# A change to a kernel

A Trainium2 kernel in raw Bass. Each change is traced through the code before it is run; then its result is given, and at the end why.

## The inputs

From the reference program:

~~~python
D_MODEL = 1024
BATCH = 1
SEQ = 512
DEPTH = 2
CHUNK = 64
N_MIXERS = 2
RWKV_HEAD = 64
RWKV_HEADS = D_MODEL // RWKV_HEAD
DECAY_LORA = 64
AAA_LORA = 64
MV_LORA = 32
GATE_LORA = 160
GN_EPS = 64e-5
CONV_WIDTH = 31
FFN_CONV_WIDTH = 3
D_FF = 2816
MEM_TOKENS = 256
XATTN_HEADS = 4
XATTN_HEAD_DIM = D_MODEL // XATTN_HEADS
NORM_EPS = 1e-6
LN_EPS = 1e-5
DEPTH_2 = 1
Q_BLOCK = 128
GLA_HEADS = 4
GLA_DK = 64
GLA_DV = 128
GLA_LOWRANK = 16
GLA_TAU = 16.0
FOX_HEADS = 8
FOX_HD = 64
CONV_W = 3
EPS = 1e-6
GLA_WIDTH = GLA_HEADS * GLA_DV
FOX_WIDTH = FOX_HEADS * FOX_HD
IN_SPLITS = (GLA_HEADS * GLA_DK, GLA_HEADS * GLA_DK, GLA_WIDTH, GLA_WIDTH, GLA_LOWRANK,
             FOX_WIDTH, FOX_WIDTH, FOX_WIDTH, FOX_HEADS, D_MODEL, D_MODEL)
IN_COLS = sum(IN_SPLITS)
IN_OFFSETS = tuple(int(v) for v in np.cumsum(IN_SPLITS)[:-1])
_drawn_inputs = setup_inputs
def setup_inputs(seed=0):
    out = dict(first_inputs(seed))
    for name, value in second_inputs(seed + 1).items():
        if name != "x":
            out[name + "_2"] = value
    return out
def setup_inputs(seed=0):
    import zlib
    import numpy as np
    out = dict(_drawn_inputs(seed))
    spreads = {}
    factors = {'mem_norm_g': 4.211,
     'norm_xattn_g': 6.365,
     'rwkv_w1': 2.908,
     'rwkv_w2': 2.832,
     'rwkv_ln_b': 3.326,
     'conv_b_in': 4.234,
     'conv_ln_b': 4.352,
     'conv_b_out': 2.736,
     'norm_mix_g_2': 3.566,
     'gla_alpha_b_2': 3.462,
     'gla_out_norm_g_2': 8.0,
     'fox_q_norm_g_2': 8.0,
     'fox_k_norm_g_2': 8.0,
     'gate_b_2': 3.801,
     'norm_ffn_g_2': 12.033,
     'conv_b_2': 16.646,
     'norm_final_g_2': 7.821}
    for name, (base, spread) in spreads.items():
        noise = np.random.default_rng([zlib.crc32(name.encode()), seed]).standard_normal(out[name].shape)
        drawn = base * np.exp(spread * noise) if base else spread * noise
        out[name] = __import__('jax').numpy.asarray(drawn.astype(out[name].dtype))
    for name, factor in factors.items():
        out[name] = (out[name] * factor).astype(out[name].dtype)
    return out
~~~

## The kernel

This version passes the check below. Parts that the changes do not touch are left out, as marked.

~~~python
from contextlib import ExitStack
import numpy as np
import concourse.bass as bass
from concourse import mybir
F32 = mybir.dt.float32
F32R = mybir.dt.float32r
ALU = mybir.AluOpType
ACT = mybir.ActivationFunctionType
AX = mybir.AxisListType
P = 128
D = 1024
KT = D // P
# ... lines 13 to 16 left out
BLOCKS = 8
SLOTS = 4
# ... lines 19 to 43 left out
MIXES = "kwagvr"
# ... lines 45 to 99 left out
        self.eng, self.sem, self.base, self.n, self.at = eng, sem, 0, 0, None
# ... lines 101 to 111 left out
class Plan:
# ... lines 113 to 118 left out
    def norm(self, stage, split=True):
        n = KT if split else 0
        self.take(stage, sq=KT, rstd=1, split=n, val=n)
    def __call__(self, stage, what):
        return self.first[stage, what]
def build_program(nc, dram):
    plan = Plan()
    plan.norm("norm0", split=False)
    plan.take("norm0", total=1)
    for m in MIXES:
        plan.take("mix" + m, split=KT, val=KT)
# ... lines 130 to 132 left out
        plan.take(stage, tile=n)
    plan.take("w2a2", full=16)
    plan.take("g2", full=6)
    plan.take("post", split=KT, val=KT)
# ... lines 137 to 139 left out
    for l in range(2):
# ... lines 141 to 157 left out
        plan.take(f"up{l}", tile=2 * FT, split=FT, val=FT, conv=2 * FT)
        plan.take(f"down{l}", tile=8, x=KT)
    plan.take("norm_h", sq=2 * KT, rstd=1, split=KT, val=KT, total=1)
# ... lines 161 to 165 left out
    plan.take("branch", tile=16, full=8, split=KT, val=KT)
# ... lines 167 to 169 left out
    plan.take("up2", tile=2 * FT, split=FT, val=FT, conv=FT)
# ... lines 171 to 173 left out
    with ctx:
# ... lines 175 to 184 left out
        def sem(name):
            return ctx.enter_context(nc.semaphore(name))
        raw = place("raw", [P, SLOTS, BLOCKS * P])
        wh = place("wh", [P, SLOTS, BLOCKS * P], F32R)
        wl = place("wl", [P, SLOTS, BLOCKS * P], F32R)
# ... lines 190 to 196 left out
        omu = place("omu", [P, 7 * KT])
# ... lines 198 to 201 left out
        sq = place("sq", [P, 2, T])
# ... lines 203 to 207 left out
        MU = {"r": 0, "w": 1, "k": 2, "v": 3, "a": 4, "g": 5}
        def x(k):
            return xt[:, k, 1:T + 1]
# ... lines 211 to 249 left out
        bonus_h, bonus_l = (at("bonus_" + n, [8, 2, T], F32R, zone + 8192 + 4096 * j) for j, n in enumerate("hl"))
        cursor[0] = zone
        keys = place("keys", [P, KT, MEM])
        vals = place("vals", [P, KT, MEM])
        vtok = place("vtok", [P, 2, D])
        cursor[0] += 4096
        smax, snegm, ssum, srec = (place("soft_" + n, [P, 4, 4]) for n in ("max", "negm", "sum", "rec"))
        cursor[0] = zone + 32768
        mem = place("mem", [P, KT, MEM])
        memh = place("memh", [P, KT, MEM], F32R)
        query = place("query", [P, KT, T])
        prob = place("prob", [P, 2, 4, MEM])
        probt = place("probt", [P, 2, 2, T])
        assert cursor[0] == yx_at
        cursor[0] = yx_at + 2048
        meml = place("meml", [P, KT, MEM], F32R)
        meml_end = cursor[0]
        headh = place("headh", [P, KT, T], F32R)
        headl = at("headl", [P, KT, T], F32R, zone + 32768)
        cursor[0] = zone
        hidh, hidl = place("hidh", [P, FT, T], F32R), place("hidl", [P, FT, T], F32R)
        cu_at = cursor[0]
        cu = place("cu", [P, 4, T + 2])
        cg, cv, sg = (place("ffn_" + n, [P, 2, T]) for n in ("cg", "cv", "sg"))
        acc_y, acc_x = (at("acc_" + n, [P, T], F32, cu_at + 8256 + 2048 * j) for j, n in enumerate("yx"))
        cursor[0] = zone + 49152
        ub = place("ub", [P, KT, T])
        glu = place("glu", [P, KT, T])
        cursor[0] = meml_end
        gp = place("gp", [P, KT, T + CONVW - 1])
        diag = [place("diag1", [P, PETAPS, P])]
        cursor[0] = zone + 24576
        cursor[0] += 4096
        diag.insert(0, place("diag0", [P, PETAPS, P]))
        assert cursor[0] <= zone + 32768
        cursor[0] = zone
        gqk = place("gqk", [P, 4, T])
        gv, fv = place("gv", [P, 4, T]), place("fv", [P, 4, T])
        fq, fk = place("fq", [P, 4, T]), place("fk", [P, 4, T])
        gr = place("gr", [P, 4, T])
        gate_a, gate_b = place("gate_a", [P, KT, T]), place("gate_b", [P, KT, T])
        small = place("small", [P, T])
        gvt, fvt = place("gvt", [P, 4, T]), place("fvt", [P, 4, T])
        ket_at = cursor[0]
        ket = place("ket", [P, 4, 256])
        hyb_at = cursor[0]
        hyb = place("hyb", [P, CONST_COLS["c_hybrid"]])
        w2g = place("w2g", [P, 256])
        gdec = place("gdec", [P, 2, NCH])
        fmax, fneg, fsum, frec = (place("fox_" + n, [P, 8, 4]) for n in ("max", "neg", "sum", "rec"))
        assert cursor[0] <= nc.sbuf_usable_end
        over = zone + 8192
        ls, le = at("ls", [P, 3, T], F32, over), at("le", [P, 3, T], F32, over + 6144)
        eb = at("eb", [P, 2, T], F32, over + 12288)
        enb = at("enb", [P, 2, T], F32, over + 6144)
        sct = at("sct", [P, 2, T], F32, over)
        states = at("gla_states", [P, NCH - 1, 2, P], F32, over + 4096)
        frs = at("frs", [P, 2, T], F32, over + 12288)
        fp = at("fox_p", [P, 2, 10 * P], F32, zone)
        fpt = at("fox_pt", [P, 2, 10 * P], F32, zone + 10240)
        yh, yl = at("yh", [P, KT, T], F32R, zone), at("yl", [P, KT, T], F32R, zone + 16384)
        gmask = hyb[:, T:T + P]
        hybr = at("hybr", [P, CONST_COLS["c_hybrid"]], F32R, hyb_at)
        ident_r, fmask_r = hybr[:, 0:P], hybr[:, T + P:T + 2 * P]
        cumh, cuml = (at("cum" + n, [P, T], F32R, ket_at + 2048 * j) for j, n in enumerate("hl"))
        FOX_OFF = [0, P, 3 * P, 6 * P]
# ... lines 316 to 323 stand in the diff
            return bank[6 + k % 2]
        def key_square(j):
            return sq[:, j, :] if j < 2 else tmp[:, j - 2, :] if j < 4 else kk[:, j - 4, :]
        raw_in = [sem(f"raw_in{i}") for i in range(SLOTS)]
        x_in = [sem(f"x_in{j}") for j in range(4)]
        par_in, common_in, selk_in, ccore_in, cpost_in, xagain_in = (
            sem(n) for n in ("par_in", "common_in", "selk_in", "ccore_in", "cpost_in", "xagain_in"))
        split_hi = sem("split_hi")
        split_done = sem("split_done")
        units_used = sem("units_used")
# ... lines 334 to 339 stand in the diff
        mid_split = sem("mid_split")
        x_ready = sem("x_ready")
        sum_mm, acc_ready = sem("sum_mm"), sem("acc_ready")
        dve_chain, act_chain = sem("dve_chain"), sem("act_chain")
        bsel_in, kss_ready, rn_ready, bsel_mm, kk_ready = (
            sem(n) for n in ("bsel_in", "kss_ready", "rn_ready", "bsel_mm", "kk_ready"))
        scan_ready, decay_ready = sem("scan_ready"), sem("decay_ready")
        bonus_mm, bonus_out, factor_ready = sem("bonus_mm"), sem("bonus_out"), sem("factor_ready")
        prep_done = sem("prep_done")
        core_in, core_x, core_v, core_a, core_s = ([sem(f"core_{e}{g}") for g in range(2)] for e in ("in", "x", "v", "a", "s"))
        mean_pe, var_pe, post_v, post_sq, post_ln, post_a, post_y, bonus_pe, bonus_split = (
            sem(n) for n in ("mean_pe", "var_pe", "post_v", "post_sq", "post_ln", "post_a", "post_y", "bonus_pe", "bonus_split"))
        act_held, pe_held = sem("act_held"), sem("pe_held")
        out_in = sem("out_in")
        half_mm = sem("half_mm")
        mem_in, mem_out, mem_back = sem("mem_in"), sem("mem_out"), sem("mem_back")
        vt_mm, vt_ready = sem("vt_mm"), sem("vt_ready")
        sc_mm, smax_ready, p_exp, p_ready = sem("sc_mm"), sem("smax_ready"), sem("p_exp"), sem("p_ready")
        pt_mm, pt_v, pt_a = sem("pt_mm"), sem("pt_v"), sem("pt_a")
        conv_ready, gate_ready = sem("conv_ready"), sem("gate_ready")
        diag_ready, tap_mm, tap_ready = sem("diag_ready"), sem("tap_mm"), sem("tap_ready")
        pad_ready, sig_ready, glu_ready, u_ready, mean_mm, uc_ready = (
            sem(n) for n in ("pad_ready", "sig_ready", "glu_ready", "u_ready", "mean_mm", "uc_ready"))
        gated = sem("gated")
        hyb_in, vt2_mm, vt2_ready, z_mm, z_ready, log_ready, cum_ready, eb_ready, qk_ready = (
            sem(n) for n in ("hyb_in", "vt2_mm", "vt2_ready", "z_mm", "z_ready", "log_ready", "cum_ready",
                             "eb_ready", "qk_ready"))
        ket_mm, ket_ready, kv_mm, kv_ready = (sem(n) for n in ("ket_mm", "ket_ready", "kv_mm", "kv_ready"))
        frs_ready, fox_scaled = sem("frs_ready"), sem("fox_scaled")
        gs_mm, gs_ready, go_mm, gla_scale, gla_done = (
            sem(n) for n in ("gs_mm", "gs_ready", "go_mm", "gla_scale", "gla_done"))
        fox_r, cum_hi, cum_lo = sem("fox_r"), sem("cum_hi"), sem("cum_lo")
        fs_mm, fmax_ready, f_exp, fp_ready, fpt_mm, fpt_v, fpt_a, fo_mm, fo_a = (
            sem(n) for n in ("fs_mm", "fmax_ready", "f_exp", "fp_ready", "fpt_mm", "fpt_v", "fpt_a", "fo_mm", "fo_a"))
        UC = SLOTS
        SC = 2
        def numbered(names, per=1, first=()):
            done = list(first) + [(what, c + ahead) for c in range(-1, NCH) for what, ahead in names
                                  if 0 <= c + ahead < NCH and (what, c + ahead) != ("S", NCH - 1)]
            return {step: per * (n + 1) for n, step in enumerate(done)}
        IN_AT = numbered((("M2", 1), ("M4", 1), ("M8", 1), ("T4", 1), ("S", 0), ("AM", 1), ("T32", 1), ("KM", 1)), 2)
        X_AT = numbered((("X", 0), ("U", 0), ("N", 2), ("Y", 0), ("TT", 1), ("T32", 1), ("Z", 1), ("T64", 1)), 2, [("N", 0)])
        ACT_AT = numbered((("M2", 1), ("X", 0), ("M4", 1), ("U", 0), ("M8", 1), ("Y", 0), ("TT", 1), ("AM", 1),
                           ("Z", 1), ("KM", 1), ("AN", 2)), 1, [("AN", 0)])
        DVE_AT = numbered((("M4", 1), ("M8", 1), ("T4", 1), ("S", 0), ("CC", 1), ("N", 2), ("T32", 1), ("BE", 1), ("T64", 1)),
                          1, [("N", 0)])
        POOL_AT = numbered((("WR", 0), ("WA", 2), ("SB", 1)))
        def when(table, what, i, ahead):
            if isinstance(i, int):
                return table[what, i + ahead]
            each = table[what, 4] - table[what, 3]
            return i * each + (table[what, 3] - (3 - ahead) * each)
        LOWS_FIRST = (UNIT0["g2"] + 3) // SLOTS
        assert UNIT0["g2"] < LOWS_FIRST * SLOTS <= UNIT0["g2"] + SLOTS
        block = ctx.enter_context(nc.Block())
        @block.sync
        def _(sp):
            for j in range(4):
                sp.dma_start(xt[:, 2 * j:2 * j + 2, 1:T + 1], dram["x"][:, 2 * j:2 * j + 2, :]).then_inc(x_in[j], 16)
            sp.dma_start(common[:, :], dram["c_common"]).then_inc(common_in, 16)
            sp.dma_start(par[:, :], dram["par"]).then_inc(par_in, 16)
            with sp.Fori(0, UNITS // SLOTS) as i:
                for s in range(SLOTS):
                    sp.wait_ge(split_done, i * SLOTS + s + 1)
                    sp.dma_start(raw[:, s, :], dram["weights"][i * SLOTS + s]).then_inc(raw_in[s], 16)
            for k in (0, 2, 4, 6):
                sp.wait_ge(x_ready, plan("down2", "x") + SC + KT + k + 2)
                sp.dma_start(dram["out"][:, k:k + 2, 0:HALF], xt[:, k:k + 2, 1:HALF + 1]).then_inc(out_in, 16)
            for k in (2, 6):
                sp.wait_ge(x_ready, plan("down2", "x") + SC + 2 * KT + 1 + k + 2)
# ... lines 410 to 420 stand in the diff
                        if c > 1:
                            pool.wait_ge(core_x[g], when(X_AT, "Y", i, -1))
                        pool.tensor_copy(WR[g][:, :, :, :], seqs[:, 0:4:3, i + 8 * g, :, :]).then_inc(core_s[g], 1)
                if n > 1:
                    for g in range(2):
                        pool.wait_ge(core_x[g], when(X_AT, "N", i, 1))
                        pool.tensor_copy(WA[g][:, :, :, :], seqs[:, 0:2, i + (8 * g + 2), :, :]).then_inc(core_s[g], 1)
                if n:
                    for g in range(2):
                        if c:
                            pool.wait_ge(core_in[g], when(IN_AT, "KM", i, 0))
                        for j in range(2):
                            pool.tensor_copy(WRE[g][:, :, j, :], seqs[:, 3 * j, i + (8 * g + 1), :, :])
# ... lines 434 to 440 stand in the diff
            pool.wait_ge(ccore_in, 16)
            for g in range(2):
                pool.tensor_copy(WRE[g][:, :, 2, :], ident64.rearrange("p (o t) -> p o t", o=1).to_broadcast([P, 4, CH]))
            core_stage(-1, 0, 2)
            with pool.Fori(0, NCH - 2) as i:
                core_stage(i, 2, 2)
            core_stage(NCH - 2, 2, 1)
            core_stage(NCH - 1, 2, 0)
            with pool.Fori(LOWS_FIRST, UNITS // SLOTS) as i:
                weight_lows(i)
        @block.tensor
        def _(pe):
            pe.sem_inc(units_used, UC)
            pe.sem_inc(sq_used, SC)
            pe.sem_inc(bonus_mm, SC)
            def product(out, slot, b, hi, lo, start, stop, rows=slice(0, P)):
                w_h, w_l = wh[rows, slot, b * P:(b + 1) * P], wl[rows, slot, b * P:(b + 1) * P]
                for w, m, first, last in ((w_h, hi, start, False), (w_h, lo, False, False), (w_l, hi, False, stop)):
                    for n in range(0, out.shape[1], HALF):
                        ins = pe.matmul(out[:, n:n + HALF], w, m[:, n:n + HALF], start=first and n == 0,
                                        stop=last and n + HALF >= out.shape[1])
                return ins
            def split_unit(u):
                pe.wait_ge(split_done, u + 1 + UC)
            def free_bank(t):
                pe.wait_ge(evacuated, t + 1)
            def part(stage, k):
                pe.wait_ge(lo_ready, plan(stage, "split") + k + 1 + SC)
            def dense(stage, source, hi, lo, n=T, units=None, skip=0, also=None):
                u0, t0 = UNIT0[stage] + skip, plan(stage, "tile") + skip
                with pe.Fori(0, (units or dict(STREAM)[stage]) // SLOTS) as i:
                    for s in range(SLOTS):
                        split_unit(i * SLOTS + (u0 + s))
                        free_bank(i * SLOTS + (t0 + s))
                        for k in range(KT):
                            if s == 0:
                                part(source, k)
                            mm = product(bank[(t0 + s) % 4][:, 0:n], (u0 + s) % SLOTS, k,
                                         hi[:, k, 0:n], lo[:, k, 0:n], k == 0, k == KT - 1)
                        mm.then_inc(units_used, 1)
                        if also:
                            also(i, s)
            def tile(stage, j, source, hi, lo, n=T):
                u, t = UNIT0[stage] + j, plan(stage, "tile") + j
                split_unit(u)
                free_bank(t)
                for k in range(KT):
                    part(source, k)
                    ins = product(bank[t % 4][:, 0:n], u % SLOTS, k, hi[:, k, 0:n], lo[:, k, 0:n],
                                  k == 0, k == KT - 1)
                ins.then_inc(units_used, 1)
            def norm_total(stage, n=T):
                pe.wait_ge(sq_used, plan(stage, "sq") + KT + SC)
                pe.matmul(bank[4][:, 0:n], ones, rstd[:, 0:n], start=True, stop=True).then_inc(sum_mm, 1)
            def down(stage, source, hi, lo):
                u0, t0 = UNIT0[stage], plan(stage, "tile")
                with pe.Fori(0, 2) as i:
                    for s in range(4):
                        free_bank(i * 4 + (t0 + s))
                        for k in range(FT):
                            j = 3 * s + k // BLOCKS
                            if k % BLOCKS == 0:
                                split_unit(i * 12 + (u0 + j))
                            if s == 0:
                                part(source, k)
                            mm = product(bank[(t0 + s) % 4][:, :], (u0 + j) % SLOTS, k % BLOCKS,
                                         hi[:, k, :], lo[:, k, :], k == 0, k == FT - 1)
# ... lines 508 to 521 left out
            for k in range(KT):
                part("mixk", k)
# ... lines 524 to 532 left out
            pe.wait_ge(h_ready, KT)
# ... lines 534 to 780 left out
            with pe.Fori(0, NCH - 2) as i:
# ... lines 782 to 947 left out
            def hybrid():
# ... lines 949 to 1101 left out
                with pe.Fori(0, 2) as i:
# ... lines 1103 to 1125 left out
                        if k % BLOCKS == BLOCKS - 1 or k == FT - 1:
                            mm.then_inc(units_used, 1)
                for h in range(2):
                    n = slice(h * HALF, (h + 1) * HALF)
                    free_bank(t0 + KT - 1 + h)
                    for k in range(FT):
                        u = u0 + 3 * (KT - 1) + k // BLOCKS
                        if h == 0 and k % BLOCKS == 0:
                            split_unit(u)
                        mm = product(bank[(t0 + KT - 1 + h) % 4][:, 0:HALF], u % SLOTS, k % BLOCKS, hidh[:, k, n],
                                     hidl[:, k, n], k == 0, k == FT - 1)
                        if h and k == 2:
                            pe.wait_ge(sq_used, plan("last", "sq") + KT - 1 + SC)
                            for j in range(2):
                                pe.matmul(bank[4 + j][:, 0:HALF], ones, rstd[:, j * HALF:(j + 1) * HALF], start=True,
                                          stop=False)
                        if h and k == 5:
                            last_total(0)
                    mm.then_inc(half_mm, 1)
                last_total(1)
            def last_total(h):
                pe.wait_ge(sq_ready, plan("last", "sq") + KT + h)
                pe.matmul(bank[4 + h][:, 0:HALF], ones, sq[:, 1, h * HALF:(h + 1) * HALF], start=False,
                          stop=True).then_inc(sum_mm, 1)
            memory_side()
            attention(0)
            ffn(0)
            convolution()
            attention(1)
            ffn(1)
            hybrid()
            ffn(2)
            last_down()
        @block.scalar
        def _(act):
            act.sem_inc(evacuated, UC)
            chain = Chain(act, act_chain)
            def hold():
                act.sem_inc(act_held, 1)
            def weight_high(u, i=None, per=SLOTS):
                if isinstance(i, int):
                    u, i = u + i * per, None
                    if u >= UNITS:
                        return
                s = u % SLOTS
                if i is None:
                    act.wait_ge(units_used, u + 1)
                    act.wait_ge(raw_in[s], 16 * (u // SLOTS) + 16)
                else:
                    act.wait_ge(units_used, i * per + (u + 1))
                    act.wait_ge(raw_in[s], i * (16 * (per // SLOTS)) + (16 * (u // SLOTS) + 16))
                    hold()
                act.activation(wh[:, s, :], raw[:, s, :], ACT.Identity).then_inc(split_hi, 1)
            def square(stage, source, n=T, ready=None):
                with act.Fori(0, KT // 2) as i:
                    for s in range(2):
                        if ready:
                            ready(i * 2 + s)
                        act.wait_ge(sq_used, i * 2 + (plan(stage, "sq") + s + 1))
                        hold()
                        act.activation(sq[:, s, 0:n], source(i * 2 + s), ACT.Square).then_inc(sq_ready, 1)
            def rsqrt(stage, bias, n=T):
                act.wait_ge(sq_used, plan(stage, "sq") + KT + SC)
                chain.step(act.activation(rstd[:, 0:n], bank[4][:, 0:n], ACT.Ln, bias=bias, scale=1.0 / D))
                chain.wait()
                act.activation(rstd[:, 0:n], rstd[:, 0:n], ACT.Exp, scale=-0.5).then_inc(rstd_ready, 1)
            def x_is_ready(stage):
# ... lines 1193 to 1202 stand in the diff
                for k in range(k0, k1):
# ... lines 1204 to 1211 stand in the diff
                    for s in range(2):
                        act.wait_ge(val_ready, i * 2 + (v0 + s + 1))
                        hold()
                        act.activation(to[:, i * 2 + s, 0:n], tmp[:, (g0 + s) % 2, 0:n],
                                       ACT.Identity).then_inc(hi_ready, 1)
            def bank_of(t):
                return bank[t % 4]
            def used(stage, j=0):
                act.wait_ge(units_used, UNIT0[stage] + j + 1 + UC)
            def seq_tile(stage, i, name, j):
                used(stage, i)
                act.activation(seq[name][:, 8 * (j // 4):8 * (j // 4) + 8, j % 4, :],
                               bank_of(plan(stage, "tile") + i).rearrange("p (c t) -> p c t", t=CH),
                               ACT.Identity).then_inc(evacuated, 1)
                weight_high(UNIT0[stage] + i + SLOTS)
            def key_tile(j):
                seq_tile(*K_AT[j], "k", j)
            def both_parts(h, whole, src, func):
                act.activation(h, src, func)
                act.activation(whole, src, func).then_inc(evacuated, 1)
            def deltas(stage, skip=0, count=8):
                x0 = plan(stage, "x") + skip
                with act.Fori(0, count // 4) as i:
                    for s in range(4):
                        act.wait_ge(x_ready, i * 4 + (x0 + s + 1 + SC))
                        act.sem_inc(evacuated, 1)
                        weight_high(UNIT0[stage] + skip + s + SLOTS, i)
            def deltas_normed(stage, per, norm, gain=None, h=acth):
                x0, sq0 = plan(stage, "x"), plan(norm, "sq")
                g0, v0 = plan(norm, "split"), plan(norm, "val")
                n = 2 if gain else 1
                with act.Fori(0, 2) as i:
                    for s in range(4):
                        for j in range(per - 1):
                            weight_high(UNIT0[stage] + s * per + j + SLOTS, i, 4 * per)
                        act.wait_ge(x_ready, i * 4 + (x0 + s + 1 + SC))
                        act.sem_inc(evacuated, 1)
                        act.wait_ge(val_ready, i * 4 + (v0 + s + 1))
                        hold()
                        act.activation(h[:, i * 4 + s, :], tmp[:, (g0 + s) % 2, :], ACT.Identity).then_inc(hi_ready, 1)
                        for j in range(n):
                            act.wait_ge(sq_used, i * (4 * n) + (sq0 + n * s + j + 1))
                            hold()
                            act.activation(sq[:, (n * s + j) % 2, :], x(i * 4 + s), ACT.Square,
                                           scale=pc(gain, i * 4 + s) if j else 1.0).then_inc(sq_ready, 1)
                        weight_high(UNIT0[stage] + (s + 1) * per - 1 + SLOTS, i, 4 * per)
            def last_deltas():
                u0, x0, sq0 = UNIT0["down2"], plan("down2", "x") + SC, plan("last", "sq")
                for m in range(KT - 1):
                    for u in range(u0 + 3 * m + SLOTS, u0 + 3 * m + 2 + SLOTS):
                        if u < UNITS:
                            weight_high(u)
                    act.wait_ge(x_ready, x0 + m + 1)
                    act.sem_inc(evacuated, 1)
                    act.wait_ge(sq_used, sq0 + m + 1)
                    act.activation(sq[:, m % 2, :], x(m), ACT.Square).then_inc(sq_ready, 1)
                    if u0 + 3 * m + 2 + SLOTS < UNITS:
                        weight_high(u0 + 3 * m + 2 + SLOTS)
                for h in range(2):
                    act.activation(tmp[:, 0, 0:1], b_eps, ACT.Ln)
                    n = slice(h * HALF, (h + 1) * HALF)
                    act.wait_ge(x_ready, x0 + KT + h * (KT + 1))
                    act.wait_ge(sq_used, sq0 + KT - 2 + SC)
                    act.activation(sq[:, 1, n], x(KT - 1)[:, n], ACT.Square).then_inc(sq_ready, 1)
                    act.wait_ge(sum_mm, plan("last", "total") + h + 1)
                    r_ = bank[4 + h][:, 0:HALF]
# ... lines 1278 to 1296 left out
            act.wait_ge(omu_ready, 1)
            assert plan("mixk", "split") == 0
            mix_part(0)
            mix_part(1)
# ... lines 1301 to 1361 left out
            def key_factor(k):
                act.activation(tmp[:, k % 2, :].rearrange("p (c t) -> p c t", t=CH), tile_of("a", k), ACT.Identity,
                               scale=pc("k_a", k), bias=omu[:, k + 6 * KT:k + 6 * KT + 1]).then_inc(factor_ready, 1)
# ... lines 1365 to 1426 left out
            def next_blocks(g, i, ahead):
                act.wait_ge(core_v[g], when(DVE_AT, "N", i, ahead))
# ... lines 1429 to 1432 left out
            with act.Fori(0, NCH - 2) as i:
# ... lines 1434 to 1446 left out
            g0, v0 = plan("post", "split"), plan("post", "val")
# ... lines 1448 to 1461 left out
            def post_high(k):
                act.wait_ge(val_ready, v0 + k + 1)
# ... lines 1464 to 1508 left out
            def evac(stage, to, func=ACT.Identity, n=T, count=None, skip=0, bias=None):
                u0, t0 = UNIT0[stage] + skip, plan(stage, "tile") + skip
                with act.Fori(0, (count or dict(STREAM)[stage]) // 4) as i:
# ... lines 1512 to 1523 left out
            def memory_side():
# ... lines 1525 to 1529 left out
                v0 = plan("norm_x0", "val")
# ... lines 1531 to 1533 left out
                for j in range(4, 16):
                    kv_tile(j)
                    if j < 12:
                        act.wait_ge(val_ready, v0 + j - 3)
# ... lines 1538 to 1577 left out
            def ffn(l):
                total_rms(f"norm_ffn{l}")
                up, c0 = f"up{l}", plan(f"up{l}", "conv")
                g0, v0 = plan(up, "split"), plan(up, "val")
                per = 2 if l < 2 else 1
                with act.Fori(0, FT // 2) as i:
# ... lines 1584 to 1589 left out
                    for s in range(2):
                        act.wait_ge(val_ready, i * 2 + (v0 + s + 1))
# ... lines 1592 to 1688 left out
            def hybrid():
# ... lines 1690 to 1831 left out
                g0, v0 = plan("branch", "split"), plan("branch", "val")
                for k in range(KT):
                    act.wait_ge(val_ready, v0 + k + 1)
# ... lines 1835 to 1854 left out
        def _(dve):
# ... lines 1856 to 1860 left out
            mul, add, sub = ALU.mult, ALU.add, ALU.subtract
# ... lines 1862 to 1869 left out
            def normed(stage, source, gain, h=None, l=None, n=T):
                dve.wait_ge(rstd_ready, plan(stage, "rstd") + 1)
                with dve.Fori(0, KT // 2) as i:
                    for s in range(2):
                        dve.wait_ge(lo_ready, i * 2 + (plan(stage, "split") + s + 1))
                        dve.scalar_tensor_tensor(
                            out=tmp[:, (plan(stage, "split") + s) % 2, 0:n], in0=source(i * 2 + s),
                            scalar=gain(i * 2 + s), in1=rstd[:, 0:n], op0=mul, op1=mul).then_inc(val_ready, 1)
# ... lines 1878 to 1880 left out
                dve.wait_ge(units_used, i * (4 * per) + (UNIT0[stage] + (skip + s + 1) * per + UC))
                b = bank_of(plan(stage, "tile") + skip + s)
                if bias:
                    ins = dve.scalar_tensor_tensor(out=xk, in0=b, scalar=pc(bias, i * 4 + s), in1=xk, op0=add, op1=add)
                else:
                    ins = dve.tensor_tensor(xk, xk, b, add)
                ins.then_inc(x_ready, 1)
            def residual(stage, skip=0, count=KT):
                with dve.Fori(0, count // 4) as i:
                    for s in range(4):
                        added(stage, 1, skip, i, s)
            def residual_normed(stage, per, norm, gain, acc, col=0, h=acth, l=actl, bias=None):
                x0, sq0, g0, n = plan(stage, "x"), plan(norm, "sq"), plan(norm, "split"), len(acc)
                for b in acc:
                    chain.step(dve.memset(b[:, :], 0.0))
                chain.wait()
                with dve.Fori(0, 2) as i:
                    for s in range(4):
                        k = i * 4 + s
                        xk, t_ = xt[:, k, 1:T + 1], tmp[:, (g0 + s) % 2, :]
                        added(stage, per, 0, i, s, bias)
                        dve.wait_ge(x_ready, i * 4 + (x0 + s + 1 + SC))
                        dve.wait_ge(lo_ready, i * 4 + (g0 + s + 1))
                        dve.tensor_scalar(t_, xk, pc(gain[0], k + col), pc(gain[1], k) if n == 2 else None,
                                          mul, mul if n == 2 else ALU.bypass).then_inc(val_ready, 1)
                        dve.wait_ge(hi_ready, i * 4 + (g0 + s + 1))
                        dve.tensor_tensor(l[:, k, :], t_, h[:, k, :].bitcast(F32), sub).then_inc(lo_ready, 1)
                        for j, b in enumerate(acc):
                            dve.wait_ge(sq_ready, i * (4 * n) + (sq0 + n * s + j + 1))
                            dve.wait_ge(sq_used, i * (4 * n) + (sq0 + n * (s - 1) + j + 1 + SC))
                            dve.tensor_tensor(b[:, :], b[:, :], sq[:, (n * s + j) % 2, :], add).then_inc(sq_used, 1)
            def residual_last():
                x0, sq0, t0 = plan("down2", "x"), plan("last", "sq"), plan("down2", "tile")
                chain.step(dve.memset(rstd[:, :], 0.0))
                chain.wait()
                for m in range(KT - 1):
                    added("down2", 3, m, 0, 0)
                    dve.wait_ge(sq_ready, sq0 + m + 1)
                    dve.wait_ge(sq_used, sq0 + m + SC)
                    dve.tensor_tensor(rstd[:, :], rstd[:, :], sq[:, m % 2, :], add).then_inc(sq_used, 1)
                for h in range(2):
                    n = slice(h * HALF, (h + 1) * HALF)
                    xk, r_ = x(KT - 1)[:, n], bank[4 + h][:, 0:HALF]
                    dve.wait_ge(half_mm, h + 1)
                    dve.tensor_tensor(xk, xk, bank_of(t0 + KT - 1 + h)[:, 0:HALF], add).then_inc(x_ready, 1)
                    dve.wait_ge(rstd_ready, plan("last", "rstd") + h + 1)
                    for k in range(KT):
                        xk = x(k)[:, n]
                        dve.scalar_tensor_tensor(out=xk, in0=xk, scalar=pc("norm_final_g_2", k), in1=r_, op0=mul,
                                                 op1=mul).then_inc(x_ready, 1)
            dve.memset(xt[:, :, 0:1], 0.0)
            for j, v in enumerate((EPS, LN_EPS, GN_EPS, 10 * LN2, -3 * LN2, EPS ** 2)):
                dve.memset(eps[:, j:j + 1], v)
            chain.step(dve.memset(rstd[:, :], 0.0))
            chain.wait()
            for k in range(KT):
                dve.wait_ge(sq_ready, plan("norm0", "sq") + k + 1)
                dve.wait_ge(sq_used, plan("norm0", "sq") + k + SC)
                dve.tensor_tensor(rstd[:, :], rstd[:, :], sq[:, k % 2, :], add).then_inc(sq_used, 1)
            dve.wait_ge(par_in, 16)
            dve.tensor_scalar(omu[:, 0:6 * KT], par[:, PCOL["mu"]:PCOL["mu"] + 6 * KT], -1.0, 1.0, mul, add)
            dve.tensor_scalar(omu[:, 6 * KT:7 * KT], par[:, PCOL["k_a"]:PCOL["k_a"] + KT], -1.0, 1.0,
                              mul, add).then_inc(omu_ready, 1)
            def token_norm(k):
                xk = xt[:, k, 1:T + 1]
                dve.scalar_tensor_tensor(out=xk, in0=xk, scalar=pc("norm_mix_g", k), in1=bank[3],
# ... lines 1947 to 1953 stand in the diff
            def mix_low(m):
                to, k = MIX_TO[MIXES[m // KT]], m % KT
                dve.wait_ge(hi_ready, plan("mixk", "split") + m + 1)
                dve.tensor_tensor(mixl[to][:, k, :], mixed_value(m), mixh[to][:, k, :].bitcast(F32),
                                  sub).then_inc(lo_ready, 1)
            def low_in_place(l, whole, h, stage, j=0):
                dve.wait_ge(evacuated, plan(stage, "tile") + j + 1 + UC)
                dve.tensor_tensor(l, whole, h.bitcast(F32), sub).then_inc(mid_split, 1)
            dve.wait_ge(rstd_ready, 1)
            for k in range(3):
                token_norm(k)
            mix_value(0)
            for m in range(len(MIXES) * KT):
                if m + 3 < KT:
                    token_norm(m + 3)
                if m + 1 < len(MIXES) * KT:
                    mix_value(m + 1)
                mix_low(m)
                if m == MIXES.index("v") * KT + 4:
                    low_in_place(midl[:, :], mid_all[:, :], midh[:, :], "lora_a")
            for j in range(2):
                low_in_place(gmidl[:, j, :], gmid_all[:, j, :], gmidh[:, j, :], "gate_in", j)
            def seq_tile(name, half, q):
                return seq[name][:, 8 * half:8 * half + 8, q, :]
            def chunks(ap):
                return ap.rearrange("p (c t) -> p c t", t=CH)
            def cumulate(k):
                half, q = divmod(k, 4)
                c_, W_ = cs[:, k % 4, :], seq_tile("w", half, q)
                for c in range(NCH):
                    ins = dve.tensor_tensor_scan(c_[:, c * CH:(c + 1) * CH], ones[:, 0:CH],
                                                 seq["w"][:, 8 * half + c, q, :], 0.0, mul, add)
                chain.step(ins)
                chain.wait()
                chain.step(dve.tensor_tensor(W_, chunks(c_), W_, sub))
            def scan(k):
                if k >= 4:
                    dve.wait_ge(prep_done, k - 2)
                s, (half, q) = k % 2, divmod(k, 4)
                W_, A_, K_, R_ = (seq_tile(n, half, q) for n in "wakr")
                k_ = kk[:, k % 4, :]
                dve.wait_ge(bsel_mm, k + 1)
                dve.scalar_tensor_tensor(out=chunks(k_), in0=K_, scalar=pc("k_k", k), in1=chunks(bank[4]),
                                         op0=mul, op1=mul).then_inc(kk_ready, 1)
                if k >= 4:
                    cumulate(k)
                dve.wait_ge(factor_ready, k + 1)
                dve.wait_ge(kk_ready, k + 1)
                chain.step(dve.tensor_tensor(K_, K_, chunks(tmp[:, s, :]), mul))
                dve.wait_ge(evacuated, plan("r", "tile") + k + 1 + UC)
                dve.wait_ge(bonus_mm, k + 1)
                chain.wait()
                chain.step(dve.scalar_tensor_tensor(out=chunks(sq[:, s, :]), in0=R_, scalar=pc("r_k", k),
                                                    in1=K_, op0=mul, op1=mul))
                dve.tensor_tensor(A_, chunks(k_), A_, mul).then_inc(scan_ready, 1)
            def decays(k):
                half, q = divmod(k, 4)
                W_, A_, K_, R_ = (seq_tile(n, half, q) for n in "wakr")
                dve.wait_ge(decay_ready, k + 1)
                chain.wait()
                dve.tensor_tensor(R_, R_, chunks(bank[5]), mul)
                dve.tensor_tensor(K_, K_, chunks(bank[7]), mul)
                dve.tensor_tensor(A_, A_, chunks(bank[7]), mul)
                dve.scalar_tensor_tensor(out=W_, in0=chunks(kk[:, k % 4, :]), scalar=-1.0, in1=W_,
                                         op0=mul, op1=mul)
                dve.tensor_scalar(plast[:, 8 * half:8 * half + 7, q], chunks(bank[5])[:, 0:7, CH - 1], 1.0, None,
                                  mul).then_inc(prep_done, 1)
# ... lines 2021 to 2044 left out
            def core_decays(g, i, ahead):
                dve.wait_ge(core_x[g], when(X_AT, "N", i, ahead))
# ... lines 2047 to 2126 left out
            with dve.Fori(0, NCH - 2) as i:
# ... lines 2128 to 2138 left out
            def post_value(n):
# ... lines 2140 to 2152 left out
                dve.scalar_tensor_tensor(out=chunks(tmp[:, (g0 + n) % 2, :]), in0=v_, scalar=pc("ln_b", n),
                                         in1=chunks(bank_of(plan("g2", "tile") + n)), op0=add, op1=mul).then_inc(val_ready, 1)
# ... lines 2155 to 2186 left out
            def attention(l):
                if l == 0:
# ... lines 2189 to 2193 left out
                    for k in range(KT):
                        dve.wait_ge(lo_ready, s0 + k + 1)
                        dve.scalar_tensor_tensor(out=stream_value(k), in0=x(k), scalar=pc("norm_xattn_g", k),
                                                 in1=bank[4], op0=mul, op1=mul).then_inc(val_ready, 1)
# ... lines 2198 to 2248 left out
            def ffn(l):
# ... lines 2250 to 2252 left out
                g0, v0 = plan(f"up{l}", "split"), plan(f"up{l}", "val")
                dve.wait_ge(rstd_ready, plan(f"norm_ffn{l}", "rstd") + 1)
                def scaled(i, s):
# ... lines 2256 to 2258 left out
                    else:
                        dve.wait_ge(val_ready, i * 2 + (v0 - 1 + s // 2))
# ... lines 2261 to 2264 left out
                with dve.Fori(0, FT // 2) as i:
# ... lines 2266 to 2284 left out
                    for s in range(2):
# ... lines 2286 to 2288 left out
                        dve.tensor_tensor(tmp[:, (g0 + s) % 2, :], sg[:, s, :], cv[:, s, :], mul).then_inc(val_ready, 1)
# ... lines 2290 to 2415 left out
            def hybrid():
# ... lines 2417 to 2440 left out
                with dve.Fori(0, KT) as k:
# ... lines 2442 to 2548 left out
                with dve.Fori(0, KT // 2) as i:
                    for s in range(2):
# ... lines 2551 to 2558 left out
                        dve.tensor_tensor(tmp[:, (g0 + s) % 2, :], ga, gb, add).then_inc(val_ready, 1)
                    lows("branch", yh, yl, i)
                residual_normed("out2", 1, "norm_ffn2", ["norm_ffn_g_2"], [rstd])
            def ffn2(scaled):
                t0, v0, g0 = plan("up2", "tile"), plan("up2", "val"), plan("up2", "split")
                with dve.Fori(0, FT // 2) as i:
# ... lines 2565 to 2582 left out
                    for s in range(2):
# ... lines 2584 to 2586 left out
                        dve.tensor_tensor(tmp[:, (g0 + s) % 2, :], sg[:, s, :], cu[:, 2 * s + 1, 2:T + 2],
                                          mul).then_inc(val_ready, 1)
# ... lines 2589 to 2689 left out
~~~

## The check

Each version is built for the chip and then run in the instruction-level simulator with its race detector on. The run must end, and the outputs must be finite and agree with the reference within bounds. A version can fail by a data race, a semaphore race, a deadlock, NaN or inf, wrong values, a read of memory that it has not written, or a refusal by the build. The simulator fills memory that was never written with NaN and refuses most reads of bytes that still belong to an earlier tile. The race detector takes semaphore waits and drains, with what follows from them, as order. Queue order serves between TensorE's matmuls and transposes, except in the row-tile case below; on another engine it does not order a compute instruction's write after an earlier compute instruction's read, whatever the distance. It also counts as data races, when nothing orders them, two engines on one PSUM bank and 32-partition quadrant, reads included; two matmuls from different row tiles of one tiling mode into one bank and quadrant; and two Pool instructions in which different Q7 cores both read or both write the same 16 partitions, the cores being counted from each operand's start partition. A wait on an engine's compute instruction covers its earlier compute instructions. Most reads of SBUF or PSUM bytes last written under another tensor's name are refused, padding included.

## Change 1, to the kernel above

~~~diff
--- before.py
+++ after.py
@@ -316,8 +316,10 @@
         FOX_TOFF = [0, 4 * P, 7 * P, 9 * P]
         psum = ctx.enter_context(nc.psum_tensor("psum", [P, 8, T], F32))
         bank = [psum[:, i, :] for i in range(8)]
+        def shared(m):
+            return m >= KT and m % 2 == 1
         def mixed_part(m):
-            return bank[4 + m % 2]
+            return sq[:, m // 2 % 2, :] if shared(m) else bank[4 + m % 2] if m < KT else bank[4 + m // 2 % 2]
         def mixed_value(m):
             return bank[6 + m % 2]
         def stream_value(k):
@@ -334,6 +336,7 @@
         tile_full = sem("tile_full")
         evacuated = sem("evacuated")
         omu_ready, h_ready, part_ready = sem("omu_ready"), sem("h_ready"), sem("part_ready")
+        odd_part = sem("odd_part")
         sq_ready, sq_used = sem("sq_ready"), sem("sq_used")
         rstd_ready = sem("rstd_ready")
         val_ready, hi_ready, lo_ready = sem("val_ready"), sem("hi_ready"), sem("lo_ready")
@@ -410,11 +413,18 @@
                 sp.dma_start(dram["out"][:, k:k + 2, HALF:T], xt[:, k:k + 2, HALF + 1:T + 1]).then_inc(out_in, 16)
         @block.gpsimd
         def _(pool):
+            def weight_low(i, s):
+                pool.wait_ge(split_hi, i * SLOTS + s + 1)
+                pool.tensor_tensor(wl[:, s, :], raw[:, s, :], wh[:, s, :].bitcast(F32),
+                                   ALU.subtract).then_inc(split_done, 1)
             def weight_lows(i):
                 for s in range(SLOTS):
-                    pool.wait_ge(split_hi, i * SLOTS + s + 1)
-                    pool.tensor_tensor(wl[:, s, :], raw[:, s, :], wh[:, s, :].bitcast(F32),
-                                       ALU.subtract).then_inc(split_done, 1)
+                    weight_low(i, s)
+            def mix_parts(*ms):
+                for m in ms:
+                    c = m % KT + MU[MIXES[m // KT]] * KT
+                    pool.wait_ge(val_ready, plan("mixk", "val") + m - 3)
+                    pool.tensor_scalar(mixed_part(m), x(m % KT), omu[:, c:c + 1], None, ALU.mult).then_inc(odd_part, 1)
             def core_stage(i, c, n):
                 if c:
                     for g in range(2):
@@ -434,7 +444,16 @@
                         pool.tensor_copy(AK[g][:, :, :, :], seqs[:, 1:3, i + (8 * g + 1), :, :])
                         pool.tensor_copy(VS[g][:, :, :], seqs[:, 4, i + (8 * g + 1), :, :]).then_inc(core_s[g], 1)
             pool.sem_inc(split_done, UC)
-            with pool.Fori(0, LOWS_FIRST) as i:
+            weight_lows(0)
+            pool.wait_ge(omu_ready, 1)
+            pool.wait_ge(h_ready, KT)
+            mix_parts(9, 11)
+            for u in range(4, 13):
+                weight_low(u // SLOTS, u % SLOTS)
+                mix_parts(4 * u - 3, 4 * u - 1)
+            for u in range(13, 16):
+                weight_low(u // SLOTS, u % SLOTS)
+            with pool.Fori(4, LOWS_FIRST) as i:
                 weight_lows(i)
             pool.wait_ge(prep_done, KT + 2)
             pool.wait_ge(evacuated, plan("v", "tile") + 8 + UC)
@@ -1193,10 +1212,12 @@
                 return lambda k: act.wait_ge(x_ready, k + (plan(stage, "x") + 1 + SC))
             def mix_part(m):
                 k, c = m % KT, m % KT + MU[MIXES[m // KT]] * KT
+                if shared(m):
+                    return
                 if m < KT:
                     act.wait_ge(h_ready, k + 1)
                 if m >= 2:
-                    act.wait_ge(val_ready, plan("mixk", "val") + m - 1)
+                    act.wait_ge(val_ready, plan("mixk", "val") + m - (1 if m <= KT else 3))
                 act.activation(mixed_part(m), x(k), ACT.Identity, scale=omu[:, c:c + 1]).then_inc(part_ready, 1)
             def mix_high(name, k0, k1):
                 to = mixh[MIX_TO[name]]
@@ -1204,8 +1225,9 @@
                     m = MIXES.index(name) * KT + k
                     act.wait_ge(val_ready, plan("mixk", "val") + m + 1)
                     act.activation(to[:, k, :], mixed_value(m), ACT.Identity).then_inc(hi_ready, 1)
-                    if m + 2 < len(MIXES) * KT:
-                        mix_part(m + 2)
+                    ahead = 2 if m < KT - 1 else 3
+                    if m + ahead < len(MIXES) * KT:
+                        mix_part(m + ahead)
             def high_part(stage, to, n=T, count=KT):
                 g0, v0 = plan(stage, "split"), plan(stage, "val")
                 with act.Fori(0, count // 2) as i:
@@ -1947,7 +1969,10 @@
                                          op0=mul, op1=mul).then_inc(h_ready, 1)
             def mix_value(m):
                 name, k = MIXES[m // KT], m % KT
-                dve.wait_ge(part_ready, m + 1)
+                if shared(m):
+                    dve.wait_ge(odd_part, (m - KT) // 2 + 1)
+                else:
+                    dve.wait_ge(part_ready, m + 1 if m < KT else KT + (m - KT) // 2 + 1)
                 dve.wait_ge(lo_ready, plan("mixk", "split") + m + 1)
                 dve.scalar_tensor_tensor(out=mixed_value(m), in0=xt[:, k, 0:T], scalar=pc("mu", k + MU[name] * KT),
                                          in1=mixed_part(m), op0=mul, op1=add).then_inc(val_ready, 1)
~~~

### Trace

1. The diff, hunk by hunk.
- `mixed_part` now gives banks 4 and 5 by `m % 2` for m < 8, banks 4 and 5 by `m // 2 % 2` for even m from 8, and `sq[:, m // 2 % 2, :]` for odd m from 9.
- A new semaphore `odd_part` appears.
- Pool gains `weight_low` and `mix_parts`.
- Pool's loop over `weight_lows` is unrolled for units 0 to 15, with `mix_parts` between units; the `Fori` then starts at 4.
- ACT's `mix_part` skips shared m and waits on `m - 3` for m > 8.
- `mix_high` runs its parts 2 ahead for m < 7 and 3 ahead afterwards.
- DVE's `mix_value` waits on `odd_part` for shared m and on a renumbered `part_ready` otherwise.

2. Coverage on Pool. MIXES has six letters, so m runs 0 to 47 and the shared m are 9, 11, ..., 47, twenty of them. `mix_parts(9, 11)` gives two. For u = 4 the call is (13, 15), for u = 8 (29, 31), for u = 12 (45, 47); nine calls give eighteen. The total is 20, in rising order. DVE waits `(m - KT) // 2 + 1`: 1 for m=9, 2 for 11, 3 for 13, 20 for 47. Each matches the producing increment, and only Pool increments `odd_part`.

3. Coverage on ACT. `mix_part(0)` and `(1)` come first; `mix_high` at m=0..6 issues 2..8; at m=7 it issues 10; at 8 it tries 11 and returns; at 9 it issues 12; at 43 it issues 46; at 44 it tries 47 and returns. Part 9 is never requested, and it is shared anyway. The increments are 8 for m < 8, then 9 for m=8, 10 for m=10, 28 for m=46. DVE asks `KT + (m - KT) // 2 + 1`: 9, 10, 28. These agree.

4. Is a PSUM bank rewritten under a DVE read? m=8 takes bank 4 + 4 % 2 = 4, last read by `mix_value(6)`, which is `val_ready` 7; the wait is m - 1 = 7. m=10 takes bank 5, last read by m=7, which is increment 8, yet the new wait asks only 10 - 3 = 7. That looks one short. However, this part is issued inside `mix_high` at m=7, after `act.wait_ge(val_ready, ... + m + 1)`, which asks 8. The earlier wait on ACT closes it. m=12 takes bank 4, last read by m=8 as increment 9, and waits for 9. m=46 takes bank 5, last read by m=42 as increment 43, and waits for 43. The value banks 6 and 7 keep their `lo_ready` wait.

5. Is a slot of `sq` rewritten too soon within the mixes? m=9 uses slot 0, 11 slot 1, 13 slot 0, 47 slot 1. The previous reader is m - 4, whose `val_ready` count is m - 3. Pool waits exactly that: 10 for m=13, 44 for m=47. The wait on DVE also orders Pool's two writes of one slot.

6. First use of `sq`. In norm0 ACT writes it and DVE reads it into `rstd`. Pool waits `h_ready, KT`; those increments come from `token_norm`, later on DVE than those adds, and a wait on an engine's compute instruction covers its earlier compute instructions. The writes by ACT were awaited by the adds through `sq_ready`. Ordered.

7. Operands of `pool.tensor_scalar`. It takes `x(m % KT)` in SBUF, a [P, 1] fp32 column of `omu`, and writes SBUF `sq`. The Trainium skill states that GpSimd cannot touch PSUM; the choice of `sq` for Pool's share keeps to that. `omu` is awaited with `omu_ready` 1, incremented by the second of the two writes, and mixes use only the first six groups, which that covers. `x` is covered by `h_ready` 8. All operands start at partition 0, so each Q7 core works on its own partitions. `mix_value` then reads only SBUF inputs starting at partition 0, in one quadrant.

8. Who later overwrites `xt` or `omu` beneath Pool? `mix_value(47)` waits `odd_part` 20, so any wait covering the end of the mixes on DVE also covers Pool's reads.

9. Deadlock at the start. Pool blocks on `weight_lows(0)`, needing `split_hi` 4, then `h_ready` 8. Token norm 7 is issued at m=4, before mix 9, so `h_ready` never needs a shared part. `mix_parts(9, 11)` needs `val_ready` 6 and 8, also before any shared part. ACT must have highs 0 to 3 out before `mix_high` 9; their places are in the left-out lines.

10. Deadlock in the middle. For u=4, parts 13 and 15 come after `weight_low` 4, whose high is issued by ACT after tile 0. So ACT must issue high 4 before `mix_high` of m=13, which waits value 13. For u=8 it is high 8 before m=29; for u=12 high 12 before m=45. That fits one tile evacuated after every four mixes from m=11. The actual interleave stands in the left-out ACT lines, so it is not decided here. In the other direction, `weight_low(8)` follows part 27, which waits `val_ready` 24; mixes that far need parts up to 23 only, already issued for u=6. No cycle shows in that direction.

11. Weight flow. `weight_low(u // SLOTS, u % SLOTS)` waits `split_hi` u + 1 and increments `split_done` once per unit, in unit order: 0-3, 4-12, 13-15, then i from 4 covers 16 on. The count SP and PE wait for is unchanged. The waits that protect `wl` and `raw` are unchanged.

12. Another user of `sq`: `key_square(j)` returns `sq[:, j, :]` for j < 2. If squares of the key tiles were written during the mixes, they would collide with Pool's parts. The lines that write them are left out, so this stays open. If they follow the last `mix_high`, ACT still needs an order after `mix_value(47)`: `mix_high` of 47 waits `val_ready` 48, which closes it, Pool included.

13. Later use of banks 4 and 5. Their last mix readers are now m=44 and m=46, earlier than before, so existing waits for the end of the mixes still cover them.

14. Weighing. Counts, slots and banks all close in the printed lines. The tightest point is the wait for m=10, closed by `mix_high`'s own wait of 8. The riskiest new access is Pool's write of `sq`, closed by `pool.wait_ge(val_ready, plan("mixk", "val") + m - 3)`. What remains is the unseen interleave of tiles and key squares, where a deadlock or a data race is possible but not shown. The forecast is a pass.

Verdict before the run: it passes the check (chance of passing: 70 in 100).

### Result

The version passed the check. It also gave the right result on a Trainium2 chip.

## Why change 1 passed

A near version deadlocked:

~~~text
DeadlockException: Deadlock detected!
simulate(): machine quiescent with 53 timeline(s) still parked — deadlock:
  core 0 I-1245: parked on SemWait { wait: SyncWait { sync_type: semaphore, id: 118, ant_name: Some("evacuated"), wait_mode: sem_ge_imm, wait_value: Some(18), wait_reg: None }, receive_overhead_ns: 29 }
  core 0 I-1263: parked on Devic
~~~

From that version to this one:

~~~diff
--- before.py
+++ after.py
@@ -1226,5 +1226,5 @@
                     act.wait_ge(val_ready, plan("mixk", "val") + m + 1)
                     act.activation(to[:, k, :], mixed_value(m), ACT.Identity).then_inc(hi_ready, 1)
-                    ahead = 2 if m < KT else 3
+                    ahead = 2 if m < KT - 1 else 3
                     if m + ahead < len(MIXES) * KT:
                         mix_part(m + ahead)
~~~

The place most easily broken is the look-ahead at the switch from unshared to shared parts. `mix_part` returns at once when `shared(m)`, so each even part from 8 must be reached by the right step of `mix_high`. With `ahead = 2 if m < KT - 1 else 3`, m=6 issues part 8, m=7 issues part 10, m=9 issues part 12, and m=43 issues part 46. The total is 8 + 20 = 28 increments of `part_ready`, exactly what `mix_value(46)` asks: `KT + (m - KT) // 2 + 1`.

In the near version, `m < KT` makes m=7 call `mix_part(9)`, which returns; m=8 calls 11, which also returns; m=9 calls 12. Part 10 is never issued, so only 27 increments exist. By the code, `mix_value(10)` would pass its wait for 10 on part 12's increment and read bank 5, still holding part 7. Each later even mix would pass only on the next even part's increment, one part late, until `mix_value(46)` parks on 28 for ever.

The message prints an `evacuated` wait for 18 among 53 parked timelines, not `part_ready`; that wait is likely downstream. The deciding rule, from the code: a semaphore's increments must add up to at least the last count the consumer waits for.

The trace in hindsight. Step 3 decided it: it listed which part each `mix_high` issues, "at m=7 it issues 10", and matched 9, 10 and 28 increments to DVE's waits. Step 4 also closed the bank 5 rewrite by `mix_high`'s own wait for 8. Step 10's weight interleave, with its guess "one tile evacuated after every four mixes from m=11", rested on left-out lines, as did step 9's highs 0 to 3, step 12's key squares and step 13's later users of banks 4 and 5. The pass settles that none of these deadlocks or races in the simulator; the correct result on the chip is a separate run.

To carry over. When part of a look-ahead's work moves to another engine and the helper returns early for it, list every index actually issued around the switch and compare the total increments with the last count the consumer waits for.
